# A change to a kernel

A Trainium2 kernel in Tile for eight cores. Each change is traced through the code before it is run; then its result is given, and at the end why.

## The inputs

From the reference program:

~~~python
D_MODEL = 1024
BATCH = 1
SEQ = 256
DEPTH = 1
HEAD_DIM = 64
FOX_HEADS = 8
NSA_HEADS = 8
NSA_KV_GROUPS = 2
NSA_HPG = NSA_HEADS // NSA_KV_GROUPS
FOX_WIDTH = FOX_HEADS * HEAD_DIM
NSA_WIDTH = NSA_HEADS * HEAD_DIM
NSA_KV_WIDTH = NSA_KV_GROUPS * HEAD_DIM
CMP_BLOCK = 32
CMP_STRIDE = 16
SEL_BLOCK = 64
SEL_TOPN = 16
WINDOW = 512
FOX_Q_BLOCK = 128
NSA_Q_BLOCK = 64
REL_BUCKETS = 32
REL_MAX_DIST = 128
N_EXPERTS = 32
TOP_K = 4
D_EXPERT = D_MODEL
SWIGLU_LIMIT = 7.0
SWIGLU_ALPHA = 1.702
MOE_BLOCK = 256
RMS_EPS = 1e-6
NEG = -1e30
BIG = 1e9
IN_SIZES = (FOX_WIDTH, FOX_WIDTH, FOX_WIDTH, FOX_HEADS, NSA_WIDTH,
            NSA_KV_WIDTH, NSA_KV_WIDTH, NSA_KV_WIDTH, NSA_KV_WIDTH, NSA_KV_WIDTH, NSA_KV_WIDTH,
            3 * NSA_HEADS, D_MODEL, D_MODEL)
IN_WIDTH = sum(IN_SIZES)
kernel_name = "hybrid_fox_nsa_moe_block"
_drawn_inputs = setup_float32
def setup_float32(seed: int = 0) -> dict:
    key = jax.random.key(0)
    ks = jax.random.split(key, 32)
    f32 = jnp.float32
    L, D, E, F = DEPTH, D_MODEL, N_EXPERTS, D_EXPERT
    def nrm(k, shape, s):
        return jax.random.normal(k, shape, f32) * s
    return {
        "x": nrm(ks[0], (BATCH, SEQ, D), 1.0),
        "c": nrm(ks[1], (BATCH, D), 1.0),
        "w_ada": nrm(ks[2], (L, D, 6 * D), 0.5 * D ** -0.5),
        "b_ada": nrm(ks[3], (L, 6 * D), 0.02),
        "g_mix_pre": 1.0 + nrm(ks[4], (L, D), 0.05),
        "g_mix_post": 1.0 + nrm(ks[5], (L, D), 0.05),
        "w_in": nrm(ks[6], (L, D, IN_WIDTH), D ** -0.5),
        "b_forget": jax.random.uniform(ks[7], (L, FOX_HEADS), f32, 3.0, 6.0),
        "pe_k": nrm(ks[8], (L, CMP_BLOCK, HEAD_DIM), 0.5),
        "pe_v": nrm(ks[9], (L, CMP_BLOCK, HEAD_DIM), 0.5),
        "w_cmp_k": nrm(ks[10], (L, CMP_BLOCK * HEAD_DIM, HEAD_DIM), (CMP_BLOCK * HEAD_DIM) ** -0.5),
        "w_cmp_v": nrm(ks[11], (L, CMP_BLOCK * HEAD_DIM, HEAD_DIM), (CMP_BLOCK * HEAD_DIM) ** -0.5),
        "w_fox_proj": nrm(ks[12], (L, FOX_WIDTH, D), FOX_WIDTH ** -0.5),
        "w_nsa_proj": nrm(ks[13], (L, NSA_WIDTH, D), NSA_WIDTH ** -0.5),
        "w_mix_out": nrm(ks[14], (L, D, D), D ** -0.5),
        "rel_bias": nrm(ks[15], (REL_BUCKETS, NSA_HEADS), 0.5),
        "g_ffn_pre": 1.0 + nrm(ks[16], (L, D), 0.05),
        "g_ffn_post": 1.0 + nrm(ks[17], (L, D), 0.05),
        "w_router": nrm(ks[18], (L, D, E), D ** -0.5),
        "b_router": nrm(ks[19], (L, E), 0.01),
        "w_gate": nrm(ks[20], (L, E, D, F), D ** -0.5),
        "b_gate": nrm(ks[21], (L, E, F), 0.01),
        "w_up": nrm(ks[22], (L, E, D, F), D ** -0.5),
        "b_up": nrm(ks[23], (L, E, F), 0.01),
        "w_down": nrm(ks[24], (L, E, F, D), F ** -0.5),
        "b_down": nrm(ks[25], (L, E, D), 0.01),
    }
def setup_float32(seed=0):
    import zlib
    import numpy as np
    out = dict(_drawn_inputs(seed))
    spreads = {}
    factors = {'pe_k': 8.0,
     'g_ffn_post': 4.176,
     'b_router': 3.065,
     'b_gate': 8.0,
     'b_up': 8.0,
     'b_down': 8.0}
    for name, (base, spread) in spreads.items():
        noise = np.random.default_rng([zlib.crc32(name.encode()), seed]).standard_normal(out[name].shape)
        drawn = base * np.exp(spread * noise) if base else spread * noise
        out[name] = __import__('jax').numpy.asarray(drawn.astype(out[name].dtype))
    for name, factor in factors.items():
        out[name] = (out[name] * factor).astype(out[name].dtype)
    return out
def setup_inputs():
    return {k: jnp.asarray(v).astype(jnp.bfloat16) for k, v in setup_float32(0).items()}
~~~

## The kernel

This version passes the check below.

~~~python
import numpy as np
import ml_dtypes
import concourse.bass as bass
from concourse import mybir
BF = mybir.dt.bfloat16
F32 = mybir.dt.float32
I32 = mybir.dt.int32
F16 = mybir.dt.float16
ACT = mybir.ActivationFunctionType
ALU = mybir.AluOpType
AX = mybir.AxisListType
ET = mybir.EngineType
ALL8 = ("core_a", "core_b", "hbm")
GROUPS = [list(range(8))]
NEG = -1e30
def input_shard_spec():
    return {
        "w_ada": (None, None, ALL8),
        "b_ada": (None, ALL8),
        "b_forget": (None, ALL8),
        "w_fox_proj": (None, None, ALL8),
        "w_nsa_proj": (None, None, ALL8),
        "w_mix_out": (None, None, ALL8),
        "rel_bias": (None, ALL8),
        "w_gate": (None, ALL8, None, None),
        "w_up": (None, ALL8, None, None),
        "w_down": (None, ALL8, None, None),
        "b_gate": (None, ALL8, None),
        "b_up": (None, ALL8, None),
        "b_down": (None, ALL8, None),
    }
def _bf(a):
    return np.ascontiguousarray(np.asarray(a, np.float32).astype(ml_dtypes.bfloat16))
def _bucket(n):
    if n < 16:
        return n
    return min(31, 16 + int(np.log(n / 16.0) / np.log(8.0) * 16))
def _constants():
    i = np.arange(128)
    ident = (i[:, None] == i[None, :]).astype(np.float32)
    upper = (i[:, None] <= i[None, :]).astype(np.float32)
    ustrict = (i[:, None] < i[None, :]).astype(np.float32)
    ones = np.ones((128, 128), np.float32)
    cmask = np.where(i[None, :] <= i[:, None], 0.0, NEG).astype(np.float32)
    iota = np.broadcast_to(np.arange(256)[None, :], (128, 256)).astype(np.float32)
    blk = (i[:, None] // 8 == i[None, :] // 8).astype(np.float32)
    sel = np.zeros((128, 128), np.float32)
    for q in range(8):
        sel[q, q::8] = 1.0
    same = (i[:, None] % 16 == np.arange(16)[None, :]).astype(np.float32)
    return _bf(np.concatenate([ident, upper, ones, ustrict, cmask, blk, sel, ident[::-1], iota, same], axis=1))
def _onehot():
    oh = np.zeros((33, 511), np.float32)
    for j in range(511):
        d = 255 - j
        if d >= 0:
            oh[_bucket(d), j] = 1.0
        else:
            oh[32, j] = NEG
    return _bf(oh)
def kernel(tc, ins, outs):
    nc = tc.nc
    with tc.manual_schedule(engines={ET.PE, ET.Activation, ET.DVE, ET.SP}):
        _kernel(tc, nc, ins, outs)
def _kernel(tc, nc, ins, outs):
    out = outs[0]
    V, S, G, T, SY = nc.vector, nc.scalar, nc.gpsimd, nc.tensor, nc.sync
    w_in = ins["w_in"]
    cst_d = nc.inline_tensor(_constants(), name="cst_tab")
    oh_d = nc.inline_tensor(_onehot(), name="onehot_tab")
    toe_d = nc.dram_tensor("toeplitz_row", [1, 512], BF)
    keep = tc.alloc_tile_pool(name="keep", bufs=1)
    wring = tc.alloc_tile_pool(name="wring", bufs=5)
    work = tc.alloc_tile_pool(name="work", bufs=1)
    early = tc.alloc_tile_pool(name="early", bufs=1)
    first = tc.alloc_tile_pool(name="first", bufs=1, side="right")
    ps = tc.alloc_tile_pool(name="ps", bufs=1, space=bass.MemoryType.PSUM)
    def bank(i, shape, dt, name):
        return ps.tile(shape, dt, name=name, tag=f"b{i}")
    flight = []
    def sp_load(o, i, cost):
        d = SY.dma_start(out=o, in_=i)
        flight.append((d, cost))
        tot = 0.0
        for p, c in reversed(flight):
            tot += c
            if tot > 4.2 and p is not d:
                tc.add_manual_dep(
                    d.ins, p.ins.name,
                    mybir.DependencyInfo(mybir.DependencyClass.Sync, mybir.DependencyReason.DATA),
                    reason="bounded queue")
                break
    crow = first.tile([8, 128], BF, name="crow")
    sp_load(crow[:], ins["c"][0, :].rearrange("(c p) -> c p", p=128), 0.1)
    cst = keep.tile([128, 1296], BF, name="cst")
    S.dma_start(out=cst[:, 0:128], in_=cst_d[:, 0:128])
    S.preload_act_table_set("natural_log_exp_and_others")
    ident = cst[:, 0:128]
    uo = cst[:, 128:384]
    upper = cst[:, 128:256]
    ones = cst[:, 256:384]
    ustrict = cst[:, 384:512]
    cmask = cst[:, 512:640]
    blk = cst[:, 640:768]
    selq = cst[:, 768:896]
    flip = cst[:, 896:1024]
    iota = cst[:, 1024:1280]
    same = cst[:, 1280:1296]
    xt = first.tile([128, 2, 1024], BF, name="xt")
    for a in range(2):
        sp_load(xt[:, a, :], ins["x"][0, 128 * a:128 * a + 128, :], 0.8)
    wada = first.tile([128, 8, 768], BF, name="wada")
    for h in range(4):
        sp_load(wada[:, 2 * h:2 * h + 2, :],
                ins["w_ada"][0, 256 * h:256 * h + 256, :].rearrange("(c p) f -> p c f", p=128), 1.2)
    rows1 = first.tile([38, 128], BF, name="rows1")
    G.dma_start(out=rows1[32:38, :], in_=ins["b_ada"][0, :].rearrange("(c p) -> c p", p=128))
    for k, nm in enumerate(("g_mix_pre", "g_mix_post", "g_ffn_pre", "g_ffn_post")):
        G.dma_start(out=rows1[8 * k:8 * k + 8, :], in_=ins[nm][0, :].rearrange("(c p) -> c p", p=128))
    oh = first.tile([33, 511], BF, name="oh")
    S.dma_start(out=oh[:], in_=oh_d[:, :])
    rb = first.tile([33, 1], BF, name="rb")
    V.memset(rb[:], 1.0)
    S.dma_start(out=rb[0:32, :], in_=ins["rel_bias"][:, :])
    bfg = early.tile([128, 1], BF, name="bfg")
    G.dma_start(out=bfg[:], in_=ins["b_forget"][:, :].to_broadcast([128, 1]))
    pe = early.tile([32, 128], BF, name="pe")
    G.dma_start(out=pe[:, 0:64], in_=ins["pe_k"][0, :, :])
    G.dma_start(out=pe[:, 64:128], in_=ins["pe_v"][0, :, :])
    pid = nc.partition_id()
    wq = early.tile([128, 8, 448], BF, name="wq")
    wn = early.tile([128, 8, 196], BF, name="wn")
    wmg = early.tile([128, 8, 256], BF, name="wmg")
    r64 = pid * 64
    g64 = (pid // 4) * 64
    def wcol(off, n):
        return w_in[0, :, bass.ds(off, n)].rearrange("(c p) f -> p c f", p=128)
    with nc.allow_non_contiguous_dma(reason="one column"):
        sp_load(wn[:, :, 192:193], wcol(pid + 1536, 1), 0.45)
    sp_load(wn[:, :, 193:196], wcol(pid * 3 + 2824, 3), 0.45)
    sp_load(wn[:, :, 0:64], wcol(r64 + 1024, 64), 0.73)
    sp_load(wn[:, :, 64:128], wcol(g64 + 2440, 64), 0.73)
    sp_load(wn[:, :, 128:192], wcol(g64 + 2696, 64), 0.73)
    sp_load(wq[:, :, 0:64], wcol(r64, 64), 0.73)
    sp_load(wq[:, :, 64:128], wcol(r64 + 1544, 64), 0.73)
    sp_load(wq[:, :, 128:192], wcol(r64 + 512, 64), 0.73)
    sp_load(wq[:, :, 192:256], wcol(g64 + 2312, 64), 0.73)
    sp_load(wq[:, :, 384:448], wcol(g64 + 2568, 64), 0.73)
    sp_load(wq[:, :, 256:320], wcol(g64 + 2056, 64), 0.73)
    sp_load(wq[:, :, 320:384], wcol(g64 + 2184, 64), 0.73)
    sp_load(cst[:, 128:1296], cst_d[:, 128:1296], 0.9)
    wc = early.tile([128, 32, 128], BF, name="wc")
    G.memset(wc[0:64, :, 0:64], 0.0)
    G.memset(wc[64:128, :, 64:128], 0.0)
    sp_load(wc[0:64, :, 64:128], ins["w_cmp_k"][0, :, :].rearrange("(j d) e -> d j e", d=64), 1.46)
    sp_load(wc[64:128, :, 0:64], ins["w_cmp_v"][0, :, :].rearrange("(j d) e -> d j e", d=64), 1.46)
    sp_load(wmg[:, :, 0:128], wcol(pid * 128 + 2848, 128), 1.46)
    sp_load(wmg[:, :, 128:256], wcol(pid * 128 + 3872, 128), 1.46)
    wfn = early.tile([128, 8, 128], BF, name="wfn")
    sp_load(wfn[0:64], ins["w_fox_proj"][0, :, :].rearrange("(h d) f -> d h f", d=64), 0.73)
    sp_load(wfn[64:128], ins["w_nsa_proj"][0, :, :].rearrange("(h d) f -> d h f", d=64), 0.73)
    wmx = early.tile([128, 8, 128], BF, name="wmx")
    sp_load(wmx[:], ins["w_mix_out"][0, :, :].rearrange("(c p) f -> p c f", p=128), 1.46)
    xo = early.tile([32, 1024], BF, name="xo")
    for a in range(2):
        sp_load(xo[16 * a:16 * a + 16, :], ins["x"][0, bass.ds(pid * 16 + 128 * a, 16), :], 0.1)
    wrt = early.tile([128, 8, 32], BF, name="wrt")
    sp_load(wrt[:], ins["w_router"][0, :, :].rearrange("(c p) e -> p c e", p=128), 0.45)
    brt = early.tile([1, 32], BF, name="brt")
    sp_load(brt[:], ins["b_router"][:, :], 0.1)
    rows2 = early.tile([96, 128], BF, name="rows2")
    sp_load(rows2[0:32, :], ins["b_gate"][0, :, :].rearrange("e (c p) -> (e c) p", p=128), 0.1)
    sp_load(rows2[32:64, :], ins["b_up"][0, :, :].rearrange("e (c p) -> (e c) p", p=128), 0.1)
    sp_load(rows2[64:96, :], ins["b_down"][0, :, :].rearrange("e (c p) -> (e c) p", p=128), 0.1)
    wexp = []
    worder = [(e, nm) for e in range(4) for nm in ("w_gate", "w_up", "w_down")]
    def load_expert(i, pool):
        e, nm = worder[i]
        w = pool.tile([128, 8, 1024], BF, name="wexp", tag="wexp")
        wexp.append(w)
        if nm == "w_gate":
            return
        if nm == "w_up":
            for fp in range(4):
                for j in (i - 1, i):
                    for h in range(2):
                        sp_load(wexp[j][:, 4 * h:4 * h + 4, 256 * fp:256 * fp + 256],
                                ins[worder[j][1]][0, e, 512 * h:512 * h + 512, 256 * fp:256 * fp + 256]
                                .rearrange("(c p) f -> p c f", p=128), 0.8)
        else:
            for j in range(4):
                for h in range(2):
                    sp_load(w[:, 4 * h:4 * h + 4, 256 * j:256 * j + 256],
                            ins[nm][0, e, 512 * h:512 * h + 512, 256 * j:256 * j + 256].rearrange("(c p) f -> p c f", p=128), 0.8)
    for i in range(5):
        load_expert(i, wring)
    gub = [[keep.tile([128, 2, 256], BF, name=f"gub{j}_{v}") for v in range(3)] for j in range(2)]
    for j in range(2):
        for v in range(3):
            V.memset(gub[j][v][:], 0.0)
    eps = keep.tile([128, 1], F32, name="eps")
    V.memset(eps[:], 1e-6)
    onesf = work.tile([128, 128], F32, name="onesf")
    V.memset(onesf[:], 1.0)
    def rstd_from(ms, o):
        S.activation(o, ms, ACT.Ln, bias=eps[0:o.shape[0], :])
        S.activation(o, o, ACT.Exp, scale=-0.5)
    identf = keep.tile([128, 128], F32, name="identf")
    V.tensor_copy(identf[:], ident)
    identh = keep.tile([128, 128], F16, name="identh")
    V.tensor_copy(identh[:], ident)
    psm = bank(0, [128, 160], BF, "psm")
    T.transpose(psm[:, 0:8], crow[:], ident[0:8, 0:8])
    sg = work.tile([128, 8], F32, name="sg")
    S.activation(sg[:], psm[:, 0:8], ACT.Exp, scale=-1.0)
    V.tensor_scalar_add(sg[:], sg[:], 1.0)
    V.reciprocal(sg[:], sg[:])
    V.tensor_mul(sg[:], sg[:], psm[:, 0:8])
    chl = work.tile([128, 8, 2], BF, name="chl")
    V.tensor_copy(chl[:, :, 0], sg[:])
    V.tensor_sub(chl[:, :, 1], sg[:], chl[:, :, 0])
    junk = first.tile([128, 2, 1024], BF, name="junk")
    ssx = work.tile([128, 2], F32, name="ssx")
    S.activation(junk[:, 0, :], xt[:, 0, :], ACT.Square, scale=1.0 / 32.0, accum_out=ssx[:, 0:1])
    V.scalar_tensor_tensor(junk[:, 1, :], xt[:, 1, :], 1.0 / 1024.0, xt[:, 1, :], op0=ALU.mult, op1=ALU.mult, accum_out=ssx[:, 1:2])
    S.activation(ssx[:], ssx[:], ACT.Ln, bias=eps[:])
    S.activation(ssx[:], ssx[:], ACT.Exp, scale=-0.5)
    dg = work.tile([128, 2, 128], F32, name="dg")
    for a in range(2):
        V.tensor_scalar_mul(dg[:, a, :], identf[:], ssx[:, a:a + 1])
    pxt = [bank(4 + j, [128, 4, 256], BF, f"pxt{j}") for j in range(2)]
    for a in range(2):
        for k in range(8):
            T.transpose(pxt[k // 4][:, k % 4, 128 * a:128 * a + 128], xt[:, a, 128 * k:128 * k + 128], ident)
    prs = bank(2, [128, 256], F32, "prs")
    for a in range(2):
        T.matmul(prs[:, 128 * a:128 * a + 128], onesf[:], dg[:, a, :], start=True, stop=True)
    rsb = work.tile([128, 256], F32, name="rsb")
    S.copy(rsb[:], prs[:])
    xnT = first.tile([128, 8, 256], F32, name="xnT")
    for j in range(2):
        V.tensor_mul(xnT[:, 4 * j:4 * j + 4, :], pxt[j][:], rsb[:].unsqueeze(1).to_broadcast([128, 4, 256]))
    T.transpose(psm[:, 8:46], rows1[:], ident[0:38, 0:38])
    cols = keep.tile([128, 38], F32, name="cols")
    V.tensor_copy(cols[:], psm[:, 8:46])
    pada = bank(1, [128, 6, 2], F32, "pada")
    for k in range(8):
        for m in range(6):
            T.matmul(pada[:, m, :], wada[:, k, 128 * m:128 * m + 128], chl[:, k, :], start=(k == 0 and m == 0), stop=(k == 7), skip_group_check=True)
    adao = work.tile([128, 6], F32, name="adao")
    V.tensor_add(adao[:], pada[:, :, 0], cols[:, 32:38])
    V.tensor_add(adao[:], adao[:], pada[:, :, 1])
    ptz = bank(3, [1, 511], F32, "ptz")
    T.matmul(ptz[:], rb[:], oh[:], start=True, stop=True)
    tzr = work.tile([1, 512], BF, name="tzr")
    V.memset(tzr[:], 0.0)
    V.tensor_copy(tzr[:, 0:511], ptz[:])
    G.dma_start(out=toe_d[:, :], in_=tzr[:])
    ada = keep.tile([128, 8, 6], F32, name="ada")
    with tc.collective(replica_groups=GROUPS, shared_outs=[ada[:]], sems=1) as cc:
        (rs,) = cc.sems
        n = cc.remote_dma_broadcast_einops(ada[:], adao[:], remote_sem=rs, repeat="R p f -> S p R f")
        cc.wait_inc(rs, n, acquire=[ada[:]])
    adaf = ada[:].rearrange("p r f -> p (r f)")
    bm = work.tile([128, 2, 256], BF, name="bm")
    for a in range(2):
        src = toe_d[0, :]
        src = bass.AP(src.tensor, src.offset + 128 - 128 * a, [[1, 128], [1, 128 * (a + 1)]])
        G.dma_start(out=bm[:, a, 0:128 * (a + 1)], in_=src)
    a1 = work.tile([128, 8], F32, name="a1")
    V.scalar_tensor_tensor(a1[:], adaf[:, 8:16], 1.0, cols[:, 0:8], op0=ALU.add, op1=ALU.mult)
    hT = early.tile([128, 8, 256], F16, name="hT")
    for k in range(8):
        if k % 2 == 0:
            V.tensor_scalar(hT[:, k, :], xnT[:, k, :], a1[:, k:k + 1], adaf[:, k:k + 1], op0=ALU.mult, op1=ALU.add)
        else:
            S.activation(hT[:, k, :], xnT[:, k, :], ACT.Identity, scale=a1[:, k:k + 1], bias=adaf[:, k:k + 1])
    first.release()
    wring1 = tc.alloc_tile_pool(name="wring1", bufs=1, side="right", reuse_waits="tile")
    load_expert(5, wring1)
    qT = work.tile([128, 256], F16, name="qT")
    kT = work.tile([128, 256], F16, name="kT")
    cT = work.tile([128, 256], F16, name="cT")
    wT = work.tile([128, 256], F16, name="wT")
    vn = work.tile([128, 2, 3, 65], F16, name="vn")
    V.memset(vn[:, :, :, 64:65], 1.0)
    pn = bank(6, [128, 2, 256], F32, "pn")
    p1 = bank(7, [128, 2, 256], F32, "p1")
    p2 = bank(4, [128, 2, 256], F32, "p2")
    for a in range(2):
        for k in range(8):
            T.matmul(pn[:, a, 0:196], hT[:, k, 128 * a:128 * a + 128], wn[:, k, :], start=(k == 0), stop=(k == 7))
    z = work.tile([128, 2], F32, name="z")
    V.tensor_scalar_add(z[:], pn[:, :, 192], bfg[:, 0:1])
    az = work.tile([128, 2], F32, name="az")
    V.scalar_tensor_tensor(az[:], z[:], -1.0, z[:], op0=ALU.mult, op1=ALU.max)
    S.activation(az[:], az[:], ACT.Exp, scale=-1.0)
    S.activation(az[:], az[:], ACT.Ln, bias=1.0)
    gts = work.tile([128, 2, 3], F32, name="gts")
    S.activation(gts[:], pn[:, :, 193:196], ACT.Exp, scale=-1.0)
    V.tensor_copy(vn[:, :, :, 0:64], pn[:, :, 0:192].rearrange("p a (m d) -> p a m d", m=3))
    nlf = work.tile([128, 2], F32, name="nlf")
    V.tensor_scalar_min(nlf[:], z[:], 0.0)
    V.tensor_sub(nlf[:], az[:], nlf[:])
    nlh = work.tile([128, 2, 2], BF, name="nlh")
    V.tensor_copy(nlh[:, 0, :], nlf[:])
    V.tensor_sub(nlh[:, 1, :], nlf[:], nlh[:, 0, :])
    nlb = work.tile([128, 4, 128], BF, name="nlb")
    V.tensor_copy(nlb[:], nlh[:].rearrange("p a b -> p (a b)").unsqueeze(2).to_broadcast([128, 4, 128]))
    for k in range(8):
        T.matmul(p1[:, 0, :], wq[:, k, 0:128], hT[:, k, :], start=(k == 0), stop=(k == 7))
    S.mul(qT[:], p1[:, 0, :], 0.125)
    for k in range(8):
        T.matmul(p1[:, 1, :], wq[:, k, 128:256], hT[:, k, :], start=(k == 0), stop=(k == 7))
    V.tensor_copy(kT[:], p1[:, 1, :])
    for k in range(8):
        T.matmul(p2[64:128, 1, :], wq[:, k, 384:448], hT[:, k, :], start=(k == 0), stop=(k == 7))
    V.tensor_copy(wT[64:128, :], p2[64:128, 1, :])
    for k in range(8):
        T.matmul(p2[:, 0, :], wq[:, k, 256:384], hT[:, k, :], start=(k == 0), stop=(k == 7))
    S.copy(cT[:], p2[:, 0, :])
    gt = work.tile([128, 2, 4], F32, name="gt")
    V.memset(gt[:, :, 0:1], 1.0)
    V.tensor_scalar_add(gts[:], gts[:], 1.0)
    V.reciprocal(gt[:, :, 1:3], gts[:, :, 1:3])
    V.reciprocal(gt[:, :, 3:4], gts[:, :, 0:1])
    V.memset(gt[0:31, 0, 3:4], 0.0)
    COL = [slice(0, 128), slice(128, 384)]
    lg = [bank(m, [128, 384], F32, f"lg{m}") for m in range(3)]
    for m, kk in ((1, kT), (2, wT)):
        for b in range(2):
            q = qT[64:128, 128 * b:128 * b + 128]
            n = 128 * (b + 1)
            c0 = COL[b].start
            T.matmul(lg[m][:, c0:c0 + n], q, kk[64:128, 0:n], start=True, stop=False)
            T.matmul(lg[m][:, c0:c0 + n], flip, bm[:, b, 0:n], start=False, stop=True)
    for b in range(2):
        q = qT[0:64, 128 * b:128 * b + 128]
        L = lg[0]
        n = 128 * (b + 1)
        c0 = COL[b].start
        T.matmul(L[:, c0:c0 + n], q, kT[0:64, 0:n], start=True, stop=False)
        T.matmul(L[:, c0 + n - 128:c0 + n], ident, cmask, start=False, stop=False)
        for hl in range(2):
            T.matmul(L[:, c0:c0 + n], nlb[:, 2 * hl, :], uo[:, 0:n], start=False, stop=(hl == 1 and b == 0))
            if b == 1:
                T.matmul(L[:, c0 + 128:c0 + 256], nlb[:, 2 * hl + 1, :], upper, start=False, stop=(hl == 1))
    ppe = bank(5, [128, 32], BF, "ppe")
    T.transpose(ppe[:], pe[:], ident[0:32, 0:32])
    pet = work.tile([128, 32], BF, name="pet")
    V.tensor_copy(pet[:], ppe[:])
    pc = bank(3, [128, 32], F32, "pc")
    for j in range(32):
        T.matmul(pc[:, 0:15], wc[:, j, :], cT[:, j:j + 225:16], start=(j == 0), stop=(j == 31))
    pcp = bank(5, [128, 1], F32, "pcp")
    for j in range(32):
        T.matmul(pcp[:], wc[:, j, :], pet[:, j:j + 1], start=(j == 0), stop=(j == 31))
    nmx = work.tile([128, 2, 4], F32, name="nmx")
    pb = [work.tile([128, 384], F16, name=f"pb{m}") for m in range(3)]
    bmc = work.tile([128, 16], BF, name="bmc")
    V.memset(bmc[:], NEG)
    V.tensor_copy(bmc[:, 0:7], bm[:, 0, 31:128:16])
    for m in (1, 2, 0):
        for b in range(2):
            V.tensor_reduce(nmx[:, b, m:m + 1], lg[m][:, COL[b]], AX.X, ALU.max, negate=True)
        for b in range(2):
            S.activation(pb[m][:, COL[b]], lg[m][:, COL[b]], ACT.Exp, bias=nmx[:, b, m:m + 1])
    pec = work.tile([128, 1], F32, name="pec")
    V.tensor_copy(pec[:], pcp[:])
    ckv = work.tile([128, 16], F16, name="ckv")
    V.tensor_scalar_add(ckv[:, 0:15], pc[:, 0:15], pec[:, 0:1])
    pvc = bank(4, [16, 64], F16, "pvc")
    T.transpose(pvc[0:15, :], ckv[0:64, 0:15], identh[0:64, 0:64])
    vc = work.tile([16, 65], F16, name="vc")
    V.memset(vc[:, 64:65], 1.0)
    V.tensor_copy(vc[0:15, 0:64], pvc[0:15, :])
    lc = bank(3, [128, 2, 16], F32, "lc")
    for b in range(2):
        q = qT[64:128, 128 * b:128 * b + 128]
        T.matmul(lc[:, b, 0:15], q, ckv[64:128, 0:15], start=True, stop=False)
        T.matmul(lc[:, b, 0:15], flip, bm[:, 1, 31:256:16] if b else bmc[:, 0:15], start=False, stop=True)
    pcb = work.tile([128, 2, 16], F16, name="pcb")
    for b in range(2):
        V.tensor_reduce(nmx[:, b, 3:4], lc[:, b, 0:15], AX.X, ALU.max, negate=True)
    for b in range(2):
        S.activation(pcb[:, b, 0:15], lc[:, b, 0:15], ACT.Exp, bias=nmx[:, b, 3:4])
    pmg = bank(6, [128, 2, 256], F32, "pmg")
    for s in range(2):
        for k in range(8):
            T.matmul(pmg[:, s, :], wmg[:, k, 128 * s:128 * s + 128], hT[:, k, :], start=(k == 0), stop=(k == 7))
    ppA = bank(4, [128, 2, 384], F16, "ppA")
    ppB = bank(5, [128, 2, 384], F16, "ppB")
    dstp = {1: ppA[:, 0, :], 2: ppA[:, 1, :], 0: ppB[:, 0, :]}
    pT = [work.tile([128, 384], F16, name=f"pT{m}") for m in range(3)]
    for m in (1, 2, 0):
        for j in range(3):
            T.transpose(dstp[m][:, 128 * j:128 * j + 128], pb[m][:, 128 * j:128 * j + 128], identh[:])
        (S.copy if m == 2 else V.tensor_copy)(pT[m][:], dstp[m])
    for b in range(2):
        T.transpose(ppB[0:15, 1, 128 * b:128 * b + 128], pcb[:, b, 0:15], identh[:])
    pcT = work.tile([16, 256], F16, name="pcT")
    S.copy(pcT[0:15, :], ppB[0:15, 1, 0:256])
    po = [bank(1 + b, [128, 4, 66], F32, f"po{b}") for b in range(2)]
    for m in (1, 2, 0):
        for b in range(2):
            o = po[b][:, m, 0:65]
            T.matmul(o, pT[m][:, 128 * b:128 * b + 128], vn[:, 0, m, :], start=True, stop=(b == 0))
            if b:
                T.matmul(o, pT[m][:, 256:384], vn[:, 1, m, :], start=False, stop=True)
    for b in range(2):
        T.matmul(po[b][:, 3, 0:65], pcT[0:15, 128 * b:128 * b + 128], vc[0:15, :], start=True, stop=True)
    rg = work.tile([128, 2, 4], F32, name="rg")
    on = work.tile([128, 2, 128], F16, name="on")
    ot = work.tile([128, 2, 64], F32, name="ot")
    pot = bank(0, [128, 2, 128], F16, "pot")
    for b in range(2):
        V.reciprocal(rg[:, b, :], po[b][:, :, 64])
    V.tensor_mul(rg[:], rg[:], gt[:])
    for b in range(2):
        S.activation(on[:, b, 0:64], po[b][:, 0, 0:64], ACT.Copy, scale=rg[:, b, 0:1])
    for b in range(2):
        V.tensor_scalar_mul(ot[:, b, :], po[b][:, 1, 0:64], rg[:, b, 1:2])
    for b in range(2):
        V.scalar_tensor_tensor(ot[:, b, :], po[b][:, 2, 0:64], rg[:, b, 2:3], ot[:, b, :], op0=ALU.mult, op1=ALU.add)
    for b in range(2):
        V.scalar_tensor_tensor(on[:, b, 64:128], po[b][:, 3, 0:64], rg[:, b, 3:4], ot[:, b, :], op0=ALU.mult, op1=ALU.add)
    for b in range(2):
        T.transpose(pot[:, b, :], on[:, b, :], identh[:])
    ob = work.tile([128, 256], F16, name="ob")
    V.tensor_copy(ob[:], pot[:].rearrange("p b q -> p (b q)"))
    oall = work.tile([128, 8, 256], F16, name="oall")
    with tc.collective(replica_groups=GROUPS, shared_outs=[oall[:]], sems=1) as cc:
        (rs,) = cc.sems
        n = cc.remote_dma_broadcast_einops(oall[:], ob[:], remote_sem=rs, repeat="R p f -> S p R f")
        cc.wait_inc(rs, n, acquire=[oall[:]])
    mgs = work.tile([128, 2, 256], F32, name="mgs")
    S.activation(mgs[:], pmg[:], ACT.Exp, scale=-1.0)
    V.tensor_scalar_add(mgs[:], mgs[:], 1.0)
    V.reciprocal(mgs[:], mgs[:])
    pyf = [bank(3, [128, 256], F32, "pyf"), bank(2, [128, 256], F32, "pyn")]
    for s in range(2):
        for h in range(8):
            T.matmul(pyf[s][:], wfn[64 * s:64 * s + 64, h, :], oall[64 * s:64 * s + 64, h, :], start=(h == 0), stop=(h == 7))
    m1 = work.tile([128, 2, 256], F32, name="m1")
    mb = work.tile([128, 256], F16, name="mb")
    for s in range(2):
        V.tensor_mul(m1[:, s, :], pyf[s][:], mgs[:, s, :])
    V.tensor_add(mb[:], m1[:, 0, :], m1[:, 1, :])
    mall = work.tile([128, 8, 256], F16, name="mall")
    with tc.collective(replica_groups=GROUPS, shared_outs=[mall[:]], sems=1) as cc:
        (rs,) = cc.sems
        n = cc.remote_dma_broadcast_einops(mall[:], mb[:], remote_sem=rs, repeat="R p f -> S p R f")
        cc.wait_inc(rs, n, acquire=[mall[:]])
    xoT = keep.tile([128, 8, 32], F32, name="xoT")
    pxo = bank(4, [128, 8, 32], BF, "pxo")
    for k in range(8):
        T.transpose(pxo[:, k, :], xo[:, 128 * k:128 * k + 128], ident[0:32, 0:32])
    V.tensor_copy(xoT[:], pxo[:])
    pcol2 = bank(5, [128, 96], BF, "pcol2")
    T.transpose(pcol2[:], rows2[:], ident[0:96, 0:96])
    bgu = keep.tile([128, 96], F32, name="bgu")
    V.tensor_copy(bgu[:], pcol2[:])
    V.tensor_scalar_add(bgu[:, 32:64], pcol2[:, 32:64], 1.0)
    gg1 = work.tile([128, 8], F32, name="gg1")
    V.tensor_mul(gg1[:], adaf[:, 16:24], cols[:, 8:16])
    a2 = work.tile([128, 8], F32, name="a2")
    V.scalar_tensor_tensor(a2[:], adaf[:, 32:40], 1.0, cols[:, 16:24], op0=ALU.add, op1=ALU.mult)
    gg2 = work.tile([128, 8], F32, name="gg2")
    V.tensor_mul(gg2[:], adaf[:, 40:48], cols[:, 24:32])
    wrf = work.tile([128, 8, 32], F32, name="wrf")
    V.tensor_copy(wrf[:], wrt[:])
    self32 = work.tile([8, 128], F32, name="self32")
    V.tensor_copy(self32[:], selq[0:8, :])
    blkf = keep.tile([128, 128], F32, name="blkf")
    V.tensor_copy(blkf[:], blk)
    selT = keep.tile([128, 8, 128], BF, name="selT")
    V.memset(selT[:], 0.0)
    for q in range(8):
        V.tensor_copy(selT[:, q, q::8], same)
    pg = bank(7, [8, 128], F32, "pg")
    T.transpose(pg[:], gg2[:], identf[:])
    g2r = work.tile([8, 128], F32, name="g2r")
    V.tensor_copy(g2r[:], pg[:])
    pg2 = bank(7, [128, 128], F32, "pg2")
    T.matmul(pg2[:], self32[:], g2r[:], start=True, stop=True)
    gg2n = keep.tile([128, 128], F32, name="gg2n")
    V.tensor_copy(gg2n[:], pg2[:])
    pmx = bank(0, [128, 256], F32, "pmx")
    for k in range(8):
        T.matmul(pmx[:], wmx[:, k, :], mall[:, k, :], start=(k == 0), stop=(k == 7))
    mx = work.tile([128, 256], F32, name="mx")
    V.tensor_copy(mx[:].rearrange("p (s a i) -> p s a i", s=8, a=2), pmx[:].rearrange("p (a s i) -> p s a i", a=2, s=8))
    mo = work.tile([128, 8, 32], F32, name="mo")
    with tc.collective(replica_groups=GROUPS, shared_outs=[mo[:]], sems=1) as cc:
        (rs,) = cc.sems
        n = cc.remote_dma_broadcast_einops(mo[:], mx[:], remote_sem=rs, rearrange="R p (S t) -> S p R t")
        cc.wait_inc(rs, n, acquire=[mo[:]])
    def bc_tok(t):
        return t.unsqueeze(2).to_broadcast([128, 8, 32])
    def bc_chunk(t):
        return t.unsqueeze(1).to_broadcast([128, 8, 32])
    sq = work.tile([128, 8, 32], BF, name="sq")
    pss = bank(1, [128, 32], F32, "pss")
    rs1 = work.tile([128, 32], F32, name="rs1")
    x2 = keep.tile([128, 8, 32], F32, name="x2")
    S.activation(sq[:], mo[:], ACT.Square, scale=1.0 / 32.0)
    for k in range(8):
        T.matmul(pss[:], ones, sq[:, k, :], start=(k == 0), stop=(k == 7))
    rstd_from(pss[:], rs1[:])
    V.tensor_mul(x2[:], mo[:], bc_tok(gg1[:]))
    V.tensor_mul(x2[:], x2[:], bc_chunk(rs1[:]))
    V.tensor_add(x2[:], x2[:], xoT[:])
    sq2 = work.tile([128, 8, 32], BF, name="sq2")
    pss2 = bank(2, [128, 32], F32, "pss2")
    rs2 = work.tile([128, 32], F32, name="rs2")
    h2 = work.tile([128, 8, 32], F32, name="h2")
    S.activation(sq2[:], x2[:], ACT.Square, scale=1.0 / 32.0)
    for k in range(8):
        T.matmul(pss2[:], ones, sq2[:, k, :], start=(k == 0), stop=(k == 7))
    rstd_from(pss2[:], rs2[:])
    V.tensor_mul(h2[:], x2[:], bc_tok(a2[:]))
    V.tensor_mul(h2[:], h2[:], bc_chunk(rs2[:]))
    V.tensor_add(h2[:], h2[:], bc_tok(adaf[:, 24:32]))
    h2b = work.tile([128, 2, 16, 8], BF, name="h2b")
    S.copy(h2b[:], h2[:].rearrange("p q (a i) -> p a i q", a=2))
    plr = bank(5, [32, 32], F32, "plr")
    for k in range(8):
        T.matmul(plr[:], h2[:, k, :], wrf[:, k, :], start=(k == 0), stop=False)
    T.matmul(plr[:], ones[0:1, 0:32], brt[:], start=False, stop=True)
    ph = bank(6, [128, 2, 128], BF, "ph")
    for a in range(2):
        T.transpose(ph[:, a, :], h2b[:, a].rearrange("p i q -> p (i q)"), ident)
    lr = work.tile([32, 32], F32, name="lr")
    V.tensor_copy(lr[:], plr[:])
    mx8 = work.tile([32, 8], F32, name="mx8")
    V.max(mx8[:], lr[:])
    nm0 = work.tile([32, 1], F32, name="nm0")
    V.tensor_scalar_mul(nm0[:], mx8[:, 0:1], -1.0)
    er = work.tile([32, 32], F32, name="er")
    S.activation(er[:], lr[:], ACT.Exp, bias=nm0[:])
    h2n = work.tile([128, 2, 128], BF, name="h2n")
    S.copy(h2n[:], ph[:])
    em = work.tile([32, 32], F32, name="em")
    es = work.tile([32, 1], F32, name="es")
    V.scalar_tensor_tensor(em[:], lr[:], mx8[:, 3:4], er[:], op0=ALU.is_ge, op1=ALU.mult, accum_out=es[:])
    V.reciprocal(es[:], es[:])
    wr = work.tile([32, 32], F32, name="wr")
    V.tensor_scalar_mul(wr[:], em[:], es[:, 0:1])
    h2all = keep.tile([128, 2, 1024], BF, name="h2all", tag="h2all")
    wall = keep.tile([128, 2, 32], F32, name="wall")
    with tc.collective(replica_groups=GROUPS, shared_outs=[h2all[:], wall[:]], sems=2) as cc:
        s1, s2 = cc.sems
        n2 = cc.remote_dma_broadcast_einops(wall[:], wr[:], remote_sem=s2, repeat="R (a i) e -> S (R i) a e", sizes={"a": 2})
        n1 = 0
        for a in range(2):
            n1 += cc.remote_dma_broadcast_einops(h2all[:, a, :], h2n[:, a, :], remote_sem=s1, repeat="R (i q) d -> S (R i) (q d)", sizes={"q": 8})
        cc.wait_inc(s2, n2, acquire=[wall[:]])
        cc.wait_inc(s1, n1, acquire=[h2all[:]])
    pe2 = bank(4, [128, 2, 128], F32, "pe2")
    x2p = work.tile([128, 2, 16, 8], F32, name="x2p")
    V.tensor_copy(x2p[:], x2[:].rearrange("p q (a i) -> p a i q", a=2))
    for a in range(2):
        T.transpose(pe2[:, a, :], x2p[:, a].rearrange("p i q -> p (i q)"), identf[:])
    x2n = keep.tile([128, 2, 128], F32, name="x2n")
    V.tensor_copy(x2n[:], pe2[:])
    ps.release()
    early.release()
    work.release()
    late = tc.alloc_tile_pool(name="late", bufs=1, reuse_waits="tile")
    wring2 = tc.alloc_tile_pool(name="wring2", bufs=2, reuse_waits="tile")
    for i in range(6, 8):
        load_expert(i, wring2)
    for i in range(8, 12):
        load_expert(i, wring)
    pm = tc.alloc_tile_pool(name="psM", bufs=1, space=bass.MemoryType.PSUM)
    def mbank(i, shape, dt, name):
        return pm.tile(shape, dt, name=name, tag=f"m{i}")
    actT = [late.tile([128, 8, 256], BF, name=f"actT{j}") for j in range(2)]
    ys = [late.tile([128, 2, 1024], BF, name=f"ys{j}") for j in range(2)]
    yT = late.tile([128, 8, 256], BF, name="yT")
    V.memset(yT[:], 0.0)
    S.preload_act_table(ACT.Sigmoid)
    w4 = late.tile([128, 2, 4], F32, name="w4")
    V.tensor_copy(w4[:], wall[:, :, bass.ds(pid * 4, 4)])
    sl = late.tile([128, 2, 4], BF, name="sl")
    V.tensor_scalar(sl[:], w4[:], 0.0, None, op0=ALU.is_gt)
    prk = mbank(0, [128, 2, 4], F32, "prk")
    T.matmul(prk[:, 0, :], ustrict, sl[:, 0, :], start=True, stop=True)
    T.matmul(prk[:, 1, :], ones, sl[:, 0, :], start=True, stop=False)
    T.matmul(prk[:, 1, :], ustrict, sl[:, 1, :], start=False, stop=True)
    pcn = mbank(1, [128, 4], F32, "pcn")
    for a in range(2):
        T.matmul(pcn[:], ones, sl[:, a, :], start=(a == 0), stop=(a == 1))
    cnt = late.tile([1, 4], I32, name="cnt")
    V.tensor_scalar_max(cnt[:], pcn[0:1, :], 32.0)
    rk = late.tile([128, 2, 4], F32, name="rk")
    V.scalar_tensor_tensor(rk[:], prk[:], 1.0, sl[:], op0=ALU.add, op1=ALU.mult)
    V.tensor_scalar_add(rk[:], rk[:], -1.0)
    P = late.tile([128, 2, 4, 256], BF, name="P", tag="P")
    Pw = late.tile([128, 2, 4, 256], F16, name="Pw")
    PT = late.tile([128, 2, 4, 256], F16, name="PT")
    def onehot(e, eng):
        for a in range(2):
            eng.tensor_scalar(P[:, a, e, :], iota, rk[:, a, e:e + 1], None, op0=ALU.is_equal)
    def weighted(e):
        for a in range(2):
            G.tensor_scalar(Pw[:, a, e, :], iota, rk[:, a, e:e + 1], w4[:, a, e:e + 1], op0=ALU.is_equal, op1=ALU.mult)
    _, nreg = nc.values_load_multi_w_load_instructions(
        cnt[0:1, 0:4], engines=[ET.PE, ET.DVE, ET.Activation], min_val=32, max_val=256, skip_runtime_bounds_check_because="a count of 256 tokens, at least 32 columns")
    onehot(0, V)
    weighted(0)
    onehot(2, G)
    weighted(1)
    onehot(3, G)
    weighted(2)
    weighted(3)
    shp = {}
    def shapes(e):
        for eng, key in ((T, "T"), (V, "V"), (S, "S")):
            r = [eng.shape_register(3 * e + j) for j in range(3)]
            past = ((nreg[e] - 1) // 128) * 127 + 1
            if key == "T":
                eng.move_shape(r, [[(1, nreg[e])], [(1, past)], [(1, past), (128, 2)]])
            elif key == "V":
                eng.move_shape(r, [[(1, nreg[e])], [(1, nreg[e]), (256, 2)], [(1, past), (128, 2)]])
            else:
                eng.move_shape(r[0:2], [[(1, nreg[e])], [(1, nreg[e]), (256, 2)]])
            shp[key, e] = r
    shapes(0)
    onehot(1, V)
    xgb = [late.tile([128, 8, 256], BF, name=f"xg{j}", tag=f"xg{j}") for j in range(2)]
    def gather(e):
        xg = xgb[e % 2]
        def step(kk):
            px = mbank(3 if kk % 2 or e else 2, [128, 2, 256], F32, "pgx")
            n = shp["T", e][0]
            for k2 in range(2):
                k = 2 * kk + k2
                for a in range(2):
                    T.matmul(px[:, k2, :].shape_from_register(n), h2all[:, a, 128 * k:128 * k + 128],
                             P[:, a, e, :].shape_from_register(n), start=(a == 0), stop=(a == 1))
            if kk % 2:
                n = shp["V", e][1]
                V.tensor_copy(xg[:, 2 * kk:2 * kk + 2, :].shape_from_register(n), px[:].shape_from_register(n))
            else:
                n = shp["S", e][1]
                S.activation(xg[:, 2 * kk:2 * kk + 2, :].shape_from_register(n), px[:].shape_from_register(n), ACT.Copy)
        return [lambda kk=kk: step(kk) for kk in range(4)]
    def transposes(e):
        ppt = mbank(2, [128, 2, 256], F16, "ppt")
        for bl in range(2):
            for a in range(2):
                T.transpose(ppt[:, bl, 128 * a:128 * a + 128], Pw[:, a, e, 128 * bl:128 * bl + 128], identh[:])
        V.tensor_copy(PT[:, :, e, :], ppt[:])
    def gate_up(e, fp, fill):
        wg, wu = wexp[3 * e:3 * e + 2]
        xg = xgb[e % 2]
        at = actT[e % 2]
        nT, nV, nS = (shp[k, e][0] for k in "TVS")
        n2V, n2S = (shp[k, e][1] for k in "VS")
        pgt = mbank(0, [128, 2, 256], F32, "pgt")
        put = mbank(1, [128, 2, 256], F32, "put")
        gs, us, th = gub[fp % 2]
        for w, p in ((wg, pgt), (wu, put)):
            for ff in range(2):
                f = 2 * fp + ff
                for k in range(8):
                    T.matmul(p[:, ff, :].shape_from_register(nT), w[:, k, 128 * f:128 * f + 128],
                             xg[:, k, :].shape_from_register(nT), start=(k == 0), stop=(k == 7))
        for ff in range(2):
            f = 8 * e + 2 * fp + ff
            V.tensor_scalar(gs[:, ff, :].shape_from_register(nV), pgt[:, ff, :].shape_from_register(nV),
                            bgu[:, f:f + 1], 7.0, op0=ALU.add, op1=ALU.min)
        S.activation(th[:].shape_from_register(n2S), gs[:].shape_from_register(n2S), ACT.Sigmoid, scale=1.702)
        for ff in range(2):
            f = 8 * e + 2 * fp + ff
            S.activation(us[:, ff, :].shape_from_register(nS), put[:, ff, :].shape_from_register(nS),
                         ACT.Identity, bias=bgu[:, 32 + f:33 + f])
        for fn in fill[0]:
            fn()
        V.tensor_mul(th[:], th[:], gs[:])
        V.tensor_scalar(us[:].shape_from_register(n2V), us[:].shape_from_register(n2V), 8.0, -6.0, op0=ALU.min, op1=ALU.max)
        V.tensor_mul(at[:, 2 * fp:2 * fp + 2, :], th[:], us[:])
        for fn in fill[1]:
            fn()
    def down(e, j):
        wd = wexp[3 * e + 2]
        at = actT[e % 2]
        py = mbank(2, [128, 2, 256], F32, "pyd")
        n = shp["T", e][0]
        for c in range(2):
            d = 256 * j + 128 * c
            for k in range(8):
                T.matmul(py[:, c, :].shape_from_register(n), wd[:, k, d:d + 128], at[:, k, :].shape_from_register(n),
                         start=(k == 0), stop=(k == 7))
        for c in range(2):
            f = 2 * j + c
            b = bgu[:, 64 + 8 * e + f:65 + 8 * e + f]
            if c:
                n = shp["V", e][0]
                V.tensor_scalar(yT[:, f, :].shape_from_register(n), py[:, c, :].shape_from_register(n), b, None, op0=ALU.add)
            else:
                n = shp["S", e][0]
                S.activation(yT[:, f, :].shape_from_register(n), py[:, c, :].shape_from_register(n), ACT.Identity, bias=b)
    def turn(e, j):
        pt = mbank(3, [128, 2, 2, 128], F32, "pyt")
        w = shp["T", e][1]
        y = ys[e % 2]
        for c in range(2):
            T.matmul(pt[:, 0, c, :], yT[:, 2 * j + c, 0:128], ident, start=True, stop=True)
        for c in range(2):
            T.matmul(pt[:, 1, c, :].shape_from_register(w), yT[:, 2 * j + c, 128:256], ident.shape_from_register(w), start=True, stop=True)
        S.copy(y[:, 0, 256 * j:256 * j + 256], pt[:, 0].rearrange("p c d -> p (c d)"))
        w2 = shp["V", e][2]
        V.tensor_copy(y[:, 1, 256 * j:256 * j + 256].shape_from_register(w2),
                      pt[:, 1].rearrange("p c d -> p (c d)").shape_from_register(w2))
    pq = {}
    def combine(e, j):
        y = ys[e % 2]
        hf = j // 2
        c0 = 256 * (j % 2)
        w = shp["T", e][2]
        for a in range(2):
            if e == 0 and c0 == 0:
                pq[a, hf] = mbank(4 + 2 * a + hf, [128, 512], F32, f"pc_{a}{hf}")
            o = pq[a, hf][:, c0:c0 + 256]
            T.matmul(o, PT[:, 0, e, 128 * a:128 * a + 128], y[:, 0, 256 * j:256 * j + 256], start=(e == 0 and c0 == 0), stop=False, skip_group_check=True)
            T.matmul(o.shape_from_register(w), PT[:, 1, e, 128 * a:128 * a + 128],
                     y[:, 1, 256 * j:256 * j + 256].shape_from_register(w), start=False, stop=(e == 3 and j % 2 == 1), skip_group_check=True)
    for fn in gather(0):
        fn()
    for e in range(4):
        if e == 0:
            shapes(1)
        for fp in range(4):
            fill = [[], []]
            if e < 3:
                fill[0].append(gather(e + 1)[fp])
            if e == 0:
                fill[0].append(lambda fp=fp: transposes(fp))
            i = 4 * (e - 1) + fp
            if i >= 2:
                fill[0].append(lambda i=i - 2: combine(i // 4, i % 4))
            if e:
                fill[1].append(lambda e=e, fp=fp: down(e - 1, fp))
            if i >= 1:
                fill[1].append(lambda i=i - 1: turn(i // 4, i % 4))
            gate_up(e, fp, fill)
        if e < 2:
            shapes(e + 2)
    S.preload_act_table_set("natural_log_exp_and_others")
    acc = late.tile([128, 2, 1024], BF, name="acc", tag="xg0")
    yin = late.tile([128, 2, 1024], BF, name="yin", tag="P")
    def leave(hf):
        for a in range(2):
            (V.tensor_copy if a else S.copy)(acc[:, a, 512 * hf:512 * hf + 512], pq[a, hf][:])
    combine(2, 2)
    down(3, 0)
    turn(2, 3)
    down(3, 1)
    turn(3, 0)
    combine(2, 3)
    down(3, 2)
    turn(3, 1)
    combine(3, 0)
    down(3, 3)
    turn(3, 2)
    combine(3, 1)
    leave(0)
    combine(3, 2)
    turn(3, 3)
    combine(3, 3)
    leave(1)
    with tc.collective(replica_groups=GROUPS, shared_outs=[yin[:]], sems=2) as cc:
        ns = []
        for hf in range(2):
            n = 0
            for a in range(2):
                c0 = slice(512 * hf, 512 * hf + 512)
                n += cc.remote_dma_broadcast_einops(yin[:, a, c0], acc[:, a, c0], remote_sem=cc.sems[hf], rearrange="R (S i) f -> S (R i) f")
            ns.append(n)
        for hf in range(2):
            cc.wait_inc(cc.sems[hf], ns[hf], acquire=[yin[:, :, 512 * hf:512 * hf + 512]])
    yrb = [mbank(2 + a, [128, 128], F32, f"yrb{a}") for a in range(2)]
    for q in range(8):
        for a in range(2):
            T.matmul(yrb[a][:], selT[:, q, :], yin[:, a, 128 * q:128 * q + 128], start=(q == 0), stop=(q == 7))
    sy = late.tile([128, 2], F32, name="sy")
    yj = late.tile([128, 2, 128], F32, name="yj")
    yr = late.tile([128, 2, 128], F32, name="yr")
    S.activation(yj[:, 0, :], yrb[0][:], ACT.Square, scale=1.0 / 32.0, accum_out=sy[:, 0:1])
    V.tensor_mul(yr[:, 1, :], yrb[1][:], gg2n[:])
    S.activation(yj[:, 1, :], yrb[1][:], ACT.Square, scale=1.0 / 32.0, accum_out=sy[:, 1:2])
    V.tensor_mul(yr[:, 0, :], yrb[0][:], gg2n[:])
    psy = mbank(0, [128, 2], F32, "psy")
    T.matmul(psy[:], blkf[:], sy[:], start=True, stop=True)
    ry = late.tile([128, 2], F32, name="ry")
    rstd_from(psy[:], ry[:])
    fo = late.tile([128, 2, 128], BF, name="fo")
    for a in range(2):
        V.scalar_tensor_tensor(fo[:, a, :], yr[:, a, :], ry[:, a:a + 1], x2n[:, a, :], op0=ALU.mult, op1=ALU.add)
    fall = keep.tile([128, 2, 1024], BF, name="fall", tag="h2all")
    with tc.collective(replica_groups=GROUPS, shared_outs=[fall[:]], sems=2) as cc:
        ns = [cc.remote_dma_broadcast_einops(fall[:, a, :], fo[:, a, :], remote_sem=cc.sems[a], repeat="R (i q) d -> S (R i) (q d)", sizes={"q": 8})
              for a in range(2)]
        for a in range(2):
            cc.wait_inc(cc.sems[a], ns[a], acquire=[fall[:, a, :]])
    for a in range(2):
        (S if a else SY).dma_start(out=out[0, 128 * a:128 * a + 128, :], in_=fall[:, a, :])
    pm.release()
    wring2.release()
    late.release()
    wring1.release()
    wring.release()
    keep.release()
~~~

## The check

Each version is built for the chip and then run in the instruction-level simulator with its race detector on. The run must end, and the outputs must be finite and agree with the reference within bounds. A version can fail by a data race, a semaphore race, a deadlock, NaN or inf, wrong values, a read of memory that it has not written, or a refusal by the build. The simulator fills memory that was never written with NaN and refuses most reads of bytes that still belong to an earlier tile. Tile gives a tile its slot at its first write; tiles of one tag take their slots in the order in which the code first writes them, while other ready work may be reordered; a deadlock over slots is found when the kernel is built.

## Change 1, to the kernel above

~~~diff
--- before.py
+++ after.py
@@ -602,18 +602,16 @@
     def onehot(e, eng):
         for a in range(2):
             eng.tensor_scalar(P[:, a, e, :], iota, rk[:, a, e:e + 1], None, op0=ALU.is_equal)
-    def weighted(e):
+    def weighted(e, eng):
         for a in range(2):
-            G.tensor_scalar(Pw[:, a, e, :], iota, rk[:, a, e:e + 1], w4[:, a, e:e + 1], op0=ALU.is_equal, op1=ALU.mult)
+            eng.tensor_scalar(Pw[:, a, e, :], iota, rk[:, a, e:e + 1], w4[:, a, e:e + 1], op0=ALU.is_equal, op1=ALU.mult)
     _, nreg = nc.values_load_multi_w_load_instructions(
         cnt[0:1, 0:4], engines=[ET.PE, ET.DVE, ET.Activation], min_val=32, max_val=256, skip_runtime_bounds_check_because="a count of 256 tokens, at least 32 columns")
     onehot(0, V)
-    weighted(0)
     onehot(2, G)
-    weighted(1)
+    weighted(2, G)
     onehot(3, G)
-    weighted(2)
-    weighted(3)
+    weighted(3, G)
     shp = {}
     def shapes(e):
         for eng, key in ((T, "T"), (V, "V"), (S, "S")):
@@ -702,6 +700,36 @@
             else:
                 n = shp["S", e][0]
                 S.activation(yT[:, f, :].shape_from_register(n), py[:, c, :].shape_from_register(n), ACT.Identity, bias=b)
+    def down3(j):
+        wd = wexp[11]
+        at = actT[1]
+        n = shp["T", 3][0]
+        for c in range(2):
+            py = mbank(c, [128, 256], F32, "pyd3")
+            f = 2 * j + c
+            for k in range(8):
+                T.matmul(py[:].shape_from_register(n), wd[:, k, 128 * f:128 * f + 128], at[:, k, :].shape_from_register(n),
+                         start=(k == 0), stop=(k == 7))
+            b = bgu[:, 88 + f:89 + f]
+            if c:
+                nv = shp["V", 3][0]
+                V.tensor_scalar(yT[:, f, :].shape_from_register(nv), py[:].shape_from_register(nv), b, None, op0=ALU.add)
+            else:
+                ns = shp["S", 3][0]
+                S.activation(yT[:, f, :].shape_from_register(ns), py[:].shape_from_register(ns), ACT.Identity, bias=b)
+    def turn3(j):
+        pt = [mbank(2, [128, 128], F32, "pyt3"), mbank(3, [128, 3, 128], F32, "pyt3")]
+        w = shp["T", 3][1]
+        y = ys[1]
+        for c in range(2):
+            T.matmul(pt[c][:, 0, :] if c else pt[c][:], yT[:, 2 * j + c, 0:128], ident, start=True, stop=True)
+        for c in range(2):
+            T.matmul(pt[1][:, 1 + c, :].shape_from_register(w), yT[:, 2 * j + c, 128:256], ident.shape_from_register(w), start=True, stop=True)
+        S.copy(y[:, 0, 256 * j:256 * j + 128], pt[0][:])
+        V.tensor_copy(y[:, 0, 256 * j + 128:256 * j + 256], pt[1][:, 0, :])
+        w2 = shp["V", 3][2]
+        V.tensor_copy(y[:, 1, 256 * j:256 * j + 256].shape_from_register(w2),
+                      pt[1][:, 1:3, :].rearrange("p c d -> p (c d)").shape_from_register(w2))
     def turn(e, j):
         pt = mbank(3, [128, 2, 2, 128], F32, "pyt")
         w = shp["T", e][1]
@@ -726,7 +754,7 @@
             o = pq[a, hf][:, c0:c0 + 256]
             T.matmul(o, PT[:, 0, e, 128 * a:128 * a + 128], y[:, 0, 256 * j:256 * j + 256], start=(e == 0 and c0 == 0), stop=False, skip_group_check=True)
             T.matmul(o.shape_from_register(w), PT[:, 1, e, 128 * a:128 * a + 128],
-                     y[:, 1, 256 * j:256 * j + 256].shape_from_register(w), start=False, stop=(e == 3 and j % 2 == 1), skip_group_check=True)
+                     y[:, 1, 256 * j:256 * j + 256].shape_from_register(w), start=False, stop=(e == 3), skip_group_check=True)
     for fn in gather(0):
         fn()
     for e in range(4):
@@ -736,8 +764,10 @@
             fill = [[], []]
             if e < 3:
                 fill[0].append(gather(e + 1)[fp])
-            if e == 0:
-                fill[0].append(lambda fp=fp: transposes(fp))
+            if e < 2 and fp > 1:
+                fill[0].append(lambda e=e, fp=fp: transposes(2 * e + fp - 2))
+            if e == 0 and fp < 2:
+                fill[1].append(lambda fp=fp: weighted(fp, V))
             i = 4 * (e - 1) + fp
             if i >= 2:
                 fill[0].append(lambda i=i - 2: combine(i // 4, i % 4))
@@ -749,50 +779,43 @@
         if e < 2:
             shapes(e + 2)
     S.preload_act_table_set("natural_log_exp_and_others")
-    acc = late.tile([128, 2, 1024], BF, name="acc", tag="xg0")
-    yin = late.tile([128, 2, 1024], BF, name="yin", tag="P")
-    def leave(hf):
+    acc = late.tile([128, 4, 2, 256], BF, name="acc", tag="xg0")
+    yin = late.tile([128, 4, 2, 256], BF, name="yin", tag="P")
+    def leave(j):
+        c0 = 256 * (j % 2)
         for a in range(2):
-            (V.tensor_copy if a else S.copy)(acc[:, a, 512 * hf:512 * hf + 512], pq[a, hf][:])
+            (V.tensor_copy if a else S.copy)(acc[:, j, a, :], pq[a, j // 2][:, c0:c0 + 256])
+    turn(2, 3)
     combine(2, 2)
-    down(3, 0)
-    turn(2, 3)
-    down(3, 1)
-    turn(3, 0)
+    down3(0)
     combine(2, 3)
-    down(3, 2)
-    turn(3, 1)
-    combine(3, 0)
-    down(3, 3)
-    turn(3, 2)
-    combine(3, 1)
-    leave(0)
-    combine(3, 2)
-    turn(3, 3)
+    turn3(0)
+    for j in range(1, 4):
+        down3(j)
+        combine(3, j - 1)
+        if j < 3:
+            leave(j - 1)
+        turn3(j)
+    leave(2)
     combine(3, 3)
-    leave(1)
-    with tc.collective(replica_groups=GROUPS, shared_outs=[yin[:]], sems=2) as cc:
-        ns = []
-        for hf in range(2):
-            n = 0
-            for a in range(2):
-                c0 = slice(512 * hf, 512 * hf + 512)
-                n += cc.remote_dma_broadcast_einops(yin[:, a, c0], acc[:, a, c0], remote_sem=cc.sems[hf], rearrange="R (S i) f -> S (R i) f")
-            ns.append(n)
-        for hf in range(2):
-            cc.wait_inc(cc.sems[hf], ns[hf], acquire=[yin[:, :, 512 * hf:512 * hf + 512]])
-    yrb = [mbank(2 + a, [128, 128], F32, f"yrb{a}") for a in range(2)]
+    leave(3)
+    with tc.collective(replica_groups=GROUPS, shared_outs=[yin[:]], sems=4) as cc:
+        ns = [cc.remote_dma_broadcast_einops(yin[:, j], acc[:, j], remote_sem=cc.sems[j], rearrange="R (S i) a f -> S (R i) a f")
+              for j in range(4)]
+        for j in range(4):
+            cc.wait_inc(cc.sems[j], ns[j], acquire=[yin[:, j]])
+    yrb = [mbank(a, [128, 128], F32, f"yrb{a}") for a in range(2)]
     for q in range(8):
         for a in range(2):
-            T.matmul(yrb[a][:], selT[:, q, :], yin[:, a, 128 * q:128 * q + 128], start=(q == 0), stop=(q == 7))
+            T.matmul(yrb[a][:], selT[:, q, :], yin[:, q // 2, a, 128 * (q % 2):128 * (q % 2) + 128], start=(q == 0), stop=(q == 7))
     sy = late.tile([128, 2], F32, name="sy")
     yj = late.tile([128, 2, 128], F32, name="yj")
     yr = late.tile([128, 2, 128], F32, name="yr")
     S.activation(yj[:, 0, :], yrb[0][:], ACT.Square, scale=1.0 / 32.0, accum_out=sy[:, 0:1])
     V.tensor_mul(yr[:, 1, :], yrb[1][:], gg2n[:])
-    S.activation(yj[:, 1, :], yrb[1][:], ACT.Square, scale=1.0 / 32.0, accum_out=sy[:, 1:2])
+    V.scalar_tensor_tensor(yj[:, 1, :], yrb[1][:], 1.0 / 1024.0, yrb[1][:], op0=ALU.mult, op1=ALU.mult, accum_out=sy[:, 1:2])
     V.tensor_mul(yr[:, 0, :], yrb[0][:], gg2n[:])
-    psy = mbank(0, [128, 2], F32, "psy")
+    psy = mbank(2, [128, 2], F32, "psy")
     T.matmul(psy[:], blkf[:], sy[:], start=True, stop=True)
     ry = late.tile([128, 2], F32, name="ry")
     rstd_from(psy[:], ry[:])
~~~

### Trace

1. The diff, in order.
   - `weighted` gains an engine argument. `weighted(2, G)` and `weighted(3, G)` stay up front; experts 0 and 1 leave that place. Buffer `Pw`.
   - New `down3(j)`: tags m0 and m1, tiles [128,256] F32, `wexp[11]`, `actT[1]`, `bgu` columns 88+f, output `yT`.
   - New `turn3(j)`: tags m2 ([128,128]) and m3 ([128,3,128]), output `ys[1]`.
   - `combine`: `stop=(e == 3)`.
   - Loop: transposes move to fp 2 and 3 of experts 0 and 1; `weighted(fp, V)` runs at e=0, fp 0 and 1.
   - Tail: `acc` and `yin` become [128,4,2,256] on tags xg0 and P; `leave(j)` works per quarter; the exchange uses 4 semaphores; `yrb` moves to m0 and m1; `psy` moves to m2; the second sum of squares moves from `S.activation` to `V.scalar_tensor_tensor`.

2. Who writes `Pw` before each transpose? At e=0, fp=0 and fp=1, fill[1] runs `weighted(0, V)` and `weighted(1, V)`. At e=0, fp=2, fill[0] runs `transposes(0)`; at fp=3, `transposes(1)`. At e=1, fp=2, `transposes(2*1+2-2)` is 2, and fp=3 gives 3. Experts 2 and 3 come from GpSimd earlier in the code. The lambdas bind `e=e, fp=fp`. Every `Pw` slice has its writer before its reader.

3. Is `weighted` legal on VectorE? It has one SBUF tensor, `iota`, and two [128,1] scalars, `rk` and `w4`, both F32. The Trainium skill's page on DVE scalar operands demands one shared dtype for two pointer scalars, and they share it. The output is fp16 in SBUF. This closes.

4. Is `PT` ready for `combine`? The first is `combine(0,0)`, at e=1, fp=2 (i=6, less 2 is 4 for i = 4*(e-1)+fp only at e=2; this arithmetic needs a correction, next step).

5. Correction: at e=1, i = fp, so fp=2 gives i=2 and `combine(0,0)`. `PT` 0 was written at e=0, fp=2. `combine(1,0)` comes at e=2, fp=2, `combine(2,0)` at e=3, fp=2, and `combine(3,0)` in the tail. Each follows its transpose.

6. Tag m2 around the moved transposes: at e=1, fp=1, fill[1] runs `down(0,1)`, whose `pyd` is drained by VectorE and ScalarE there. At fp=2, `ppt` takes m2 and `V.tensor_copy(PT...)` drains it; then `down(0,2)` takes m2. Each occupant's readers stand before the next first write on the manually ordered engines. No slot cycle appears.

7. Tail order by hand. The loop ends (e=3, fp=3, i=11) with `combine(2,1)`, `down(2,3)`, `turn(2,2)`. Then come `turn(2,3)`, `combine(2,2)`, `down3(0)`, `combine(2,3)`, `turn3(0)`; j=1: `down3(1)`, `combine(3,0)`, `leave(0)`, `turn3(1)`; j=2: `down3(2)`, `combine(3,1)`, `leave(1)`, `turn3(2)`; j=3: `down3(3)`, `combine(3,2)`, `turn3(3)`; then `leave(2)`, `combine(3,3)`, `leave(3)`. Every combine follows its turn, and every leave its combine.

8. `down3` indices: f runs 0 to 7, `bgu[:, 88+f:89+f]` ends at 96 of 96. `worder[11]` is (3, "w_down"). `shapes(3)` ran after e=1. The `actT[1]` tile is expert 3's. Tags m0 and m1 were last `pgt` and `put` of `gate_up(3,3)`, whose readers precede. Each 1 KiB tile fits a bank.

9. `turn3`: m3 holds 3*128*4 = 1536 bytes. All its matmuls use start=True but write disjoint columns and never accumulate; the skill says `first_mm` clears bits and leaves data. ScalarE reads m2 while VectorE reads m3. The register shape on `pt[1][:, 1:3, :]` sees blocks 128 apart, inside 256 contiguous elements, as in `y`. With past=1, `combine` reads the same one column per block. Nothing unwritten is read.

10. `leave(0)` reads banks m4 and m6 at columns 0:256, and `combine(3,1)` writes columns 256:512 of the same banks. Is that a collision? Both use the tile `pq[a, 0]`, and Tile's bank tracker serializes two engines on one bank within a tensor. The same covers `leave(2)` and `combine(3,3)`. The earlier stop on even j does nothing to the bits: the PSUM page measures `last_mm` as without observable effect.

11. Exchange: `acc` is 4*2*256*2 = 4096 bytes, equal to xg0's 8*256*2; `yin` matches P's 2*4*256*2. Expert 3 uses xg1, so xg0's last readers are in `gate_up(2, ...)`; P's last reader is `gather(3)`. The pattern `"R (S i) a f -> S (R i) a f"` sends 16 partitions to each of 8 cores. Each quarter has its own semaphore and its own `acquire`. Reading `yin[:, q // 2, a, 128 * (q % 2)...]`: q=0 is quarter 0 column 0, q=5 is quarter 2 column 128 (d=640), q=7 is quarter 3 column 128 (d=896). These are correct.

12. `yrb` on m0 and m1 follows `pyd3`; `psy` on m2 follows `pyt3`. All earlier readers precede. The q loop accumulates one group per bank.

13. The new line: `V.scalar_tensor_tensor(yj[:, 1, :], yrb[1][:], 1.0 / 1024.0, yrb[1][:], op0=ALU.mult, op1=ALU.mult, accum_out=sy[:, 1:2])`. The scale equals (1/32)². What are its operands? `yrb[1]` is an `mbank` tile, so both tensor inputs lie in PSUM. The skill's PSUM page allows a VectorE instruction at most one tensor input from PSUM; with two, the second reads as zeros and the chip reports no error. The exemptions, pointer scalars and the MATCH_VALUE_LOAD pairs, do not cover it. The earlier line of this form, on `junk`, reads `xt` twice from SBUF, so it is no precedent.

14. Consequence if it were built with the chip's behaviour: the product is 0, `sy[:, 1]` is 0, `psy[:, 1]` is 0, and `rstd_from` gives (1e-6)^-0.5 = 1000 for tokens 128 to 255. The values are finite and far too large. If the builder applies the operand rule, the refusal comes first. The printed lines do not show whether the builder checks it.

15. Weighing: the moved experts, the slots, the bank sharing and the quarter exchange all close. The two-PSUM-input instruction breaks a hardware operand rule on every schedule. A refusal at build is the most likely first failure; wrong values come next, and a simulator that reads both inputs faithfully would let it through.

Verdict before the run: the build refuses it (chance of passing: 23 in 100).

### Result

The version was refused by the build.

~~~text
AssertionError: scalar_tensor_tensor: in0 and in1 cannot both be in PSUM; an instruction reads at most one non-scalar input from PSUM (copy one to SBUF first)
~~~

## Trying a fix

Step 13 found this fault: the refused `scalar_tensor_tensor` takes `yrb[1][:]` as both in0 and in1, and `yrb[1]` is a PSUM tile. One operand needs an SBUF copy; `yj[:, 1, :]` can hold it, keeping the square on VectorE. No other printed Vector line has two PSUM inputs.

~~~diff
--- before.py
+++ after.py
@@ -814,5 +814,6 @@
     S.activation(yj[:, 0, :], yrb[0][:], ACT.Square, scale=1.0 / 32.0, accum_out=sy[:, 0:1])
     V.tensor_mul(yr[:, 1, :], yrb[1][:], gg2n[:])
-    V.scalar_tensor_tensor(yj[:, 1, :], yrb[1][:], 1.0 / 1024.0, yrb[1][:], op0=ALU.mult, op1=ALU.mult, accum_out=sy[:, 1:2])
+    V.tensor_copy(yj[:, 1, :], yrb[1][:])
+    V.scalar_tensor_tensor(yj[:, 1, :], yrb[1][:], 1.0 / 1024.0, yj[:, 1, :], op0=ALU.mult, op1=ALU.mult, accum_out=sy[:, 1:2])
     V.tensor_mul(yr[:, 0, :], yrb[0][:], gg2n[:])
     psy = mbank(2, [128, 2], F32, "psy")
~~~

The copy writes every F32 element of `yj[:, 1, :]` before it is read, so the instruction has one PSUM and one SBUF input and sums the same squares. Output and in1 coincide exactly, as with `ot` earlier, and no space is added. The remaining risk is a second fault that the build refusal hid, in the `turn3` register shapes, the m0 to m3 slots or the four-semaphore exchange; the trace closes these, so passing is likely. Chance of passing: 87 in 100.

The patched version passed the check.

The patched version passed, which bears out the cause. It was not run on a chip. The patch cures the fault: `yrb[1]` is now the one PSUM input, and `yj[:, 1, :]` is read from SBUF. It keeps the square on VectorE at the price of one more instruction there. An `ACT.Square` activation on ScalarE, as in the starting kernel, would also do, but would take back that line's move.

## Why change 1 failed

The Trainium skill's PSUM page gives the deciding rule: a VectorE instruction takes at most one tensor input from PSUM, pointer scalars not counted. Naming the same tile twice does not count as one input. Before the change, the square of `yrb[1]` was `S.activation(..., ACT.Square, scale=1.0 / 32.0, accum_out=sy[:, 1:2])`, which has one tensor input.

On a chip. The build refuses this version, so no program exists and nothing reaches a chip.

The trace in hindsight. The forecast was right, and step 13 decided it. Step 4 is false in "i=6, less 2 is 4": at e=1, fp=2, i = 4*(1-1)+2 = 2, and less 2 is 0, giving `combine(0,0)`; step 5 set this right. Step 14 left open "whether the builder checks it"; the message settles that it does. Its values for a built version, a zero sum and a factor of 1000, were not run. The patched version keeps the moved `weighted` calls, `down3`, `turn3` and the quarter exchange, so the check accepts those places, which steps 2 to 12 closed.

To carry over. When a sum of squares moves from a one-input ScalarE activation to a VectorE instruction that takes the tensor as both inputs, check which pool that tensor comes from. The limit is one tensor input from PSUM, for two different tiles as for the same tile named twice; pointer scalars do not count.
